# A change to a kernel

A Trainium2 kernel in Tile for eight cores. Each change is traced through the code before it is run; then its result is given, and at the end why.

## The inputs

From the reference program:

~~~python
D_MODEL = 1024
BATCH = 1
SEQ = 1024
DEPTH = 2
GRID_W = 64
CTX_LEN = 256
ROPE_BASE = 10000.0
A_HEADS = 4
A_DQK = D_MODEL // (8 * A_HEADS)
A_DV = 2 * A_DQK
A_WIDTH = A_HEADS * A_DV
A_QK = A_HEADS * 2 * A_DQK
Q_BLOCK = 128
B_HEADS = 4
B_DK = D_MODEL // (4 * B_HEADS)
B_DV = D_MODEL // (4 * B_HEADS)
B_WIDTH = B_HEADS * B_DV
B_QK = B_HEADS * B_DK
RET_CHUNK = 128
RET_LOG_GAMMA = tuple(math.log(1.0 - 2.0 ** (-5 - h)) for h in range(B_HEADS))
C_GROUPS = 4
C_WIDTH = D_MODEL // 4
C_GW = C_WIDTH // C_GROUPS
POOL_WINDOWS = (2, 4, 8, 16)
D_WIDTH = D_MODEL // 4
CONV_K = 31
MIX_WIDTH = A_WIDTH + B_WIDTH + C_WIDTH + D_WIDTH
D_FF = ((8 * D_MODEL + 3 * 256 - 1) // (3 * 256)) * 256
COL_SIZES = (A_QK, A_WIDTH, B_QK, B_WIDTH, A_QK, B_QK, B_WIDTH, B_WIDTH, C_WIDTH, 2 * D_WIDTH)
CTX_COLS = A_QK + A_WIDTH + B_QK + B_WIDTH
IN_COLS = sum(COL_SIZES)
kernel_name = 'hybrid_diffusion_parallel_groups'
_drawn_inputs = setup_float32
def setup_float32(seed: int = 0) -> dict:
    key = jax.random.key(0)
    ks = jax.random.split(key, 28)
    L, D = DEPTH, D_MODEL
    def nrm(k, shape, s):
        return jax.random.normal(k, shape, jnp.float32) * s
    def gain(k, shape):
        return 1.0 + 0.1 * jax.random.normal(k, shape, jnp.float32)
    return {
        'x': nrm(ks[0], (BATCH, SEQ, D), 1.0),
        'c': nrm(ks[1], (BATCH, D), 1.0),
        'ctx': nrm(ks[2], (BATCH, CTX_LEN, D), 1.0),
        'c_ctx': nrm(ks[3], (D,), 1.0),
        'w_ada': nrm(ks[4], (L, D, 6 * D), 0.5 * D ** -0.5),
        'b_ada': nrm(ks[5], (L, 6 * D), 0.02),
        'g_pre_mix': gain(ks[6], (L, D)),
        'g_post_mix': gain(ks[7], (L, D)),
        'g_pre_ffn': gain(ks[8], (L, D)),
        'g_post_ffn': gain(ks[9], (L, D)),
        'w_in': nrm(ks[10], (L, D, IN_COLS), D ** -0.5),
        'w_out': nrm(ks[11], (L, MIX_WIDTH, D), MIX_WIDTH ** -0.5),
        'lam_q1': nrm(ks[12], (L, A_DQK), 0.1),
        'lam_k1': nrm(ks[13], (L, A_DQK), 0.1),
        'lam_q2': nrm(ks[14], (L, A_DQK), 0.1),
        'lam_k2': nrm(ks[15], (L, A_DQK), 0.1),
        'g_subln': gain(ks[16], (L, A_DV)),
        'w_pool': nrm(ks[17], (L, C_GROUPS, C_GW, C_GW), C_GW ** -0.5),
        's_pool': 0.5 + 0.1 * jax.random.normal(ks[18], (L, C_WIDTH), jnp.float32),
        'conv_w': nrm(ks[19], (L, CONV_K, 1, D_WIDTH), CONV_K ** -0.5),
        'conv_b': nrm(ks[20], (L, D_WIDTH), 0.02),
        'conv_ln_g': gain(ks[21], (L, D_WIDTH)),
        'conv_ln_b': nrm(ks[22], (L, D_WIDTH), 0.02),
        'w_conv_out': nrm(ks[23], (L, D_WIDTH, D_WIDTH), D_WIDTH ** -0.5),
        'w_ffn_gate': nrm(ks[24], (L, D, D_FF), D ** -0.5),
        'w_ffn_up': nrm(ks[25], (L, D, D_FF), D ** -0.5),
        'w_ffn_down': nrm(ks[26], (L, D_FF, D), D_FF ** -0.5),
    }
def setup_float32(seed=0):
    import zlib
    import numpy as np
    out = dict(_drawn_inputs(seed))
    spreads = {}
    factors = {'lam_q1': 26.857,
     'lam_k1': 5.361,
     'lam_q2': 8.0,
     'lam_k2': 200.0,
     'conv_b': 8.0,
     'conv_ln_g': 2.724,
     'conv_ln_b': 35.899,
     'g_subln': 3.816,
     's_pool': 3.522}
    for name, (base, spread) in spreads.items():
        noise = np.random.default_rng([zlib.crc32(name.encode()), seed]).standard_normal(out[name].shape)
        drawn = base * np.exp(spread * noise) if base else spread * noise
        out[name] = jnp.asarray(drawn.astype(out[name].dtype))
    for name, factor in factors.items():
        out[name] = (out[name] * factor).astype(out[name].dtype)
    return out
def setup_inputs():
    return {k: jnp.asarray(v).astype(jnp.bfloat16) for k, v in setup_float32(0).items()}
~~~

## The kernel

This version passes the check below. Parts that the changes do not touch are left out, as marked.

~~~python
import math
import numpy as np
import concourse.bass as bass
import concourse.tile as tile
from concourse import mybir
F32 = mybir.dt.float32
BF16 = mybir.dt.bfloat16
ALU = mybir.AluOpType
ACTF = mybir.ActivationFunctionType
AX = mybir.AxisListType
RG = [list(range(8))]
P = 128
KT = 8
TL = 128
TC = 32
# ... lines 16 to 25 left out
def _tables():
    f = np.zeros((8, P, F_N), np.float32)
    b = np.zeros((8, P, B_N), np.float32)
    def rope(d, t):
        nf = d // 4
        inv = np.float32(10000.0) ** (-np.arange(nf, dtype=np.float32) / np.float32(nf))
        row = (t // 64).astype(np.float32)
        col = (t % 64).astype(np.float32)
        ang = np.concatenate([row[:, None] * inv, col[:, None] * inv], -1)
# ... lines 35 to 41 left out
    for r in range(8):
# ... lines 43 to 52 left out
        cc = np.arange(128)[None]
        j = np.arange(128)
        if bwd:
            dt = np.where(m >= cc, np.exp(lg * np.maximum(m - cc, 0)), 0.0)
            dq = np.exp(lg * (128.0 - j))
            we = np.exp(lg * j)
        else:
            dt = np.where(cc >= m, np.exp(lg * np.maximum(cc - m, 0)), 0.0)
            dq = np.exp(lg * (j + 1.0))
            we = np.exp(lg * (127.0 - j))
        f[r, :, F_DT:F_DT + 128] = dt * 0.125 / dq[None]
        f[r, :, F_WE + bwd] = we * 0.125
        f[r, :, F_CD] = math.exp(lg * 128)
        f[r, :, F_EPS] = 4e-6 / (dq * dq)
        f[r, :, F_HM + r % 2] = 1.0
        i16 = np.arange(16)
        for g, w in enumerate(WINS):
            b[r, :, B_BC + g * 128:B_BC + (g + 1) * 128] = band(w, 1024, t, t)
            b[r, 0:16, B_BH + g * 128:B_BH + (g + 1) * 128] = band(w, 1024, r * 128 - 16 + i16, t)
            b[r, 16:32, B_BH + g * 128:B_BH + (g + 1) * 128] = band(w, 1024, r * 128 + 128 + i16, t)
            for sg in range(2):
                t0 = sg * 128 + 16 * r
                rs = 16 * sg
                co = B_BX + g * 32 + 16 * sg
                b[r, 96 + rs:112 + rs, co:co + 16] = band(w, 256, t0 + i16, t0 + i16)
                for base, dt_ in ((32, -16), (64, 16)):
                    src = t0 + dt_
                    if 0 <= src < 256:
                        row = base + 16 * (src // 128)
                        b[r, row:row + 16, co:co + 16] = band(w, 256, src + i16, t0 + i16)
        b[r, 0:16, B_SEL:B_SEL + 16] = np.eye(16)
        b[r, 16:32, B_SEL + 16:B_SEL + 32] = np.eye(16)
        for sg in range(2):
            t0 = sg * 128 + 16 * r
            co = B_SEL + 32 + 48 * sg
            b[r, 96 + 16 * sg:112 + 16 * sg, co + 16:co + 32] = np.eye(16)
            for base, dt_, k_ in ((32, -16, 0), (64, 16, 32)):
                src = t0 + dt_
                if 0 <= src < 256:
                    row = base + 16 * (src // 128)
                    b[r, row:row + 16, co + k_:co + k_ + 16] = np.eye(16)
    return f, _bf16(b)
def kernel(tc: tile.TileContext, ins: dict, outs: list) -> None:
    nc = tc.nc
    V, S, G, T = nc.vector, nc.scalar, nc.gpsimd, nc.tensor
    out = outs[0]
    ftab, btab = _tables()
    ftab_d = nc.inline_tensor(ftab, name="ftab")
    btab_d = nc.inline_tensor(btab, name="btab")
    ident_d = nc.inline_tensor(_bf16(np.eye(P)), name="identb")
    identf_d = nc.inline_tensor(np.eye(P, dtype=np.float32), name="identf")
    pid = nc.sync.partition_id()
    pidv = nc.vector.partition_id()
    pidg = nc.gpsimd.partition_id()
    from contextlib import ExitStack
    with ExitStack() as es:
        es.enter_context(nc.allow_low_precision(reason="bf16 operands"))
# ... lines 110 to 116 stand in the diff
        def pss(shape, dt=F32):
            return ps.tile(shape, dt, name="s", tag="s", bufs=3)
        ENG = {mybir.EngineType.PE, mybir.EngineType.DVE, mybir.EngineType.Activation, mybir.EngineType.SP}
        def after(inst, dep):
            tc.add_manual_dep(inst.ins, dep.ins.name, mybir.DependencyInfo(mybir.DependencyClass.Sync, mybir.DependencyReason.DATA), reason="stream gate")
        def exp_set():
            S.activation(out=dume[:], in_=dum[:], func=ACTF.Exp)
        startup = tc.manual_schedule(engines=ENG)
        startup.__enter__()
        dum = per.tile([P, 1], F32, name="dum")
        dume = per.tile([P, 1], F32, name="dume")
        V.memset(dum[:], 0.0)
        exp_set()
        cs_raw = per.tile([P, 2, KT], BF16, name="cs_raw")
        nc.sync.dma_start(out=cs_raw[:, 0, :], in_=ins["c"][:, :].rearrange("o (p k) -> p (o k)", k=KT))
        nc.sync.dma_start(out=cs_raw[:, 1, :], in_=ins["c_ctx"][:].rearrange("(p k) -> p k", k=KT))
        def wtile(name):
            return wp.tile([P, 4096], BF16, name=name, tag="w")
        wada = [ins["w_ada"][l].rearrange("(p k) c -> p k c", k=KT) for l in range(2)]
        wa = wtile("wa0")
        wa0 = wa[:, 0:2048].rearrange("p (k c) -> p k c", k=KT)
        nc.sync.dma_start(out=wa0, in_=wada[0][:, :, bass.ds(pid * 256, 256)])
        brow = per.tile([1, 1536], BF16, name="brow")
        nc.sync.dma_start(out=brow[:, 0:256], in_=ins["b_ada"][0:1, bass.ds(pid * 256, 256)])
        x_sb = wk.tile([P, 1024], BF16, name="x_sb", tag="x")
        nc.sync.dma_start(out=x_sb[:], in_=ins["x"][0])
        c_sb = wk.tile([TC, 1024], BF16, name="c_sb", tag="c")
        for b in range(2):
            nc.sync.dma_start(out=c_sb[16 * b:16 * b + 16, :], in_=ins["ctx"][0, bass.ds(pid * 16 + 128 * b, 16), :])
        ident = per.tile([P, P], BF16, name="ident")
        nc.scalar.dma_start(out=ident[:], in_=ident_d[:, :])
        identf = per.tile([P, P], F32, name="identf")
        VOFF = {}
        vrow = per.tile([16, P], BF16, name="vrow")
        vrow2 = per.tile([64, P], BF16, name="vrow2")
        o = 0
        vlist = []
        for nm_, n in (("g_pre_mix", 8), ("g_post_mix", 8), ("g_pre_ffn", 8), ("g_post_ffn", 8),
                       ("conv_b", 2), ("conv_ln_g", 2), ("conv_ln_b", 2), ("s_pool", 2)):
            VOFF[nm_] = (o, n)
            vlist.append((nm_, o, n))
            o += 2 * n
        def vcol(nm_, l, i=0, n=1):
            o_, w_ = VOFF[nm_]
            return vt[:, o_ + w_ * l + i:o_ + w_ * l + i + n]
        cw_raw = per.tile([31, 2, 256], BF16, name="cw_raw")
        nc.scalar.dma_start(out=cw_raw[:], in_=ins["conv_w"][:, :, :, :].rearrange("l k o c -> k l (o c)"))
        ones = per.tile([P, P], BF16, name="ones")
        V.memset(ones[:], 1.0 / 1024)
        ones4 = per.tile([P, 1], BF16, name="ones4")
        V.memset(ones4[:], 1.0 / 256)
        zer = per.tile([1, 640], BF16, name="zer")
        V.memset(zer[:], 0.0)
        one2 = per.tile([1, 2], BF16, name="one2")
        V.memset(one2[:], 1.0)
        pdv = per.tile([P, 8], BF16, name="pdv")
        pdg = per.tile([P, 8], BF16, name="pdg")
        V.tensor_copy(out=pdv[:, 0:4], in_=ones[:, bass.ds((pidv % 2) * 4 + 2, 4)])
        V.tensor_copy(out=pdv[:, 4:5], in_=ones[:, bass.ds(pidv % 2, 1)])
        cs = per.tile([P, KT, 2], BF16, name="cs")
        cth = per.tile([P, KT, 2], F32, name="cth")
        csv = cs_raw[:].rearrange("p v k -> p k v")
        S.activation(out=cth[:], in_=csv, func=ACTF.Tanh, scale=0.5)
        V.tensor_scalar(out=cth[:], in0=cth[:], scalar1=0.5, scalar2=0.5, op0=ALU.mult, op1=ALU.add)
        V.tensor_tensor(out=cs[:], in0=cth[:], in1=csv, op=ALU.mult)
        nc.scalar.dma_start(out=identf[:], in_=identf_d[:, :])
        for nm_, o, n in vlist[:1]:
            nc.scalar.dma_start(out=vrow[o:o + 2 * n, :], in_=ins[nm_][:, :].rearrange("l (r q) -> (l r) q", q=P))
        def mod_mm(w_ap, n, bo, dst):
            pm = psm([2, 512])
            T.matmul(pm[:, 0:n], one2[:], brow[:, bo:bo + n], start=True, stop=False)
            for k in range(KT):
                T.matmul(pm[:, 0:n], cs[:, k, :], w_ap[:, k, :], start=False, stop=(k == KT - 1))
            return S.copy(out=dst, in_=pm[:, 0:n])
        cw = per.tile([P, 2, 2, 31], BF16, name="cw")
        def small_vecs():
            pv = psm([P, 4, 32], BF16)
            for l in range(2):
                for c_ in range(2):
                    T.transpose(pv[:, 2 * l + c_, 0:31], cw_raw[:, l, 128 * c_:128 * c_ + 128], ident[0:31, 0:31])
            V.tensor_scalar(out=cw[:].rearrange("p l c k -> p (l c) k"), in0=pv[:, :, 0:31], scalar1=0.5, scalar2=None, op0=ALU.mult)
        def build_diag(l, pieces=((0, 16), (16, 31))):
            dg = [wk.tile([P, 31, P], BF16, name="diag", tag="diag", bufs=2) for _ in range(2)]
            def piece(c_, j0, j1):
                V.tensor_tensor(out=dg[c_][:, j0:j1, :], in0=ident[:].unsqueeze(1).to_broadcast([P, j1 - j0, P]),
                                in1=cw[:, l, c_, j0:j1].unsqueeze(2).to_broadcast([P, j1 - j0, P]), op=ALU.mult)
            return dg, [lambda c_=c_, a=a, b=b: piece(c_, a, b) for c_ in range(2) for a, b in pieces]
        diag, diag_pieces = build_diag(0)
        def dg_small():
            small_vecs()
            diag_pieces[0]()
            diag_pieces[1]()
        mrow0 = per.tile([2, 256], F32, name="mrow0")
        dg_small()
        mod0 = mod0c = mod_mm(wa0, 256, 0, mrow0[:])
        mall0 = wk.tile([16, 2, P], F32, name="mall0", tag="A")
        with tc.collective(replica_groups=RG, shared_outs=[mall0[:]], sems=1) as cc:
            (rs,) = cc.sems
            inc = cc.remote_dma_broadcast_einops(mall0[:], mrow0[:], remote_sem=rs, repeat="R v (t q) -> S (R t) v q", sizes={"t": 2})
            cc.wait_inc(rs, inc, acquire=[mall0[:]])
        pg0 = G.tensor_copy(out=pdg[:, 0:1], in_=ones[:, bass.ds(pidg + 1, 1)])
        G.tensor_copy(out=pdg[:, 1:2], in_=ones[:, bass.ds((pidg + 7) % 8, 1)])
        G.tensor_copy(out=pdg[:, 2:3], in_=ones[:, bass.ds((pidg + 1) % 8, 1)])
        after(pg0, mod0c)
        def load_in(l, j0=0, j1=6, gate=None, split=False):
            res = []
            wi = ins["w_in"][l].rearrange("(k p) c -> p k c", p=P)
            for j in range(j0, j1):
                n = 512 if j < 5 else 256
                t_ = wtile(f"win{l}_{j}")
                ap = t_[:, 0:8 * n].rearrange("p (k c) -> p k c", k=KT)
                if split:
                    nc.sync.dma_start(out=ap[:, 0:4], in_=wi[:, 0:4, 512 * j:512 * j + n])
                    ins_ = nc.sync.dma_start(out=ap[:, 4:8], in_=wi[:, 4:8, 512 * j:512 * j + n])
                else:
                    ins_ = nc.sync.dma_start(out=ap, in_=wi[:, :, 512 * j:512 * j + n])
                if gate is not None:
                    after(ins_, gate)
                    gate = None
                res.append(ap)
            return res
        def load_rows(nm, l, nkt, step=4, gate=None):
            res = []
            w = ins[nm][l].rearrange("(k p) c -> p k c", p=P)
            for k0 in range(0, nkt, step):
                n = min(step, nkt - k0)
                t_ = wtile(f"{nm}{l}_{k0}")
                ap = t_[:, 0:n * 1024].rearrange("p (k c) -> p k c", k=n)
                ins_ = nc.sync.dma_start(out=ap, in_=w[:, k0:k0 + n, :])
                if gate is not None:
                    after(ins_, gate)
                    gate = None
                res += [ap[:, i, :] for i in range(n)]
            return res
        def load_gu(l):
            res = {"g": [], "u": []}
            wg = ins["w_ffn_gate"][l].rearrange("(k p) c -> p k c", p=P)
            wu = ins["w_ffn_up"][l].rearrange("(k p) c -> p k c", p=P)
            for c0 in range(0, DFF, 512):
                n = min(512, DFF - c0)
                for key, w in (("g", wg), ("u", wu)):
                    t_ = wtile(f"{key}{l}_{c0}")
                    ap = t_[:, 0:8 * n].rearrange("p (k c) -> p k c", k=KT)
                    nc.sync.dma_start(out=ap, in_=w[:, :, c0:c0 + n])
                    res[key] += [ap[:, :, 128 * i:128 * i + 128] for i in range(n // 128)]
            return res
        ft = per.tile([P, F_N], F32, name="ft")
        bt = per.tile([P, B_N], BF16, name="bt")
        wa1 = []
        def load_ada(i, gate=None):
            l, c0, n, o = ((0, 2048, 512, 256), (1, 0, 256, 768), (1, 2048, 512, 1024))[i]
            t_ = wtile(f"wa{l}_{c0}")
            ap = t_[:, 0:8 * n].rearrange("p (k c) -> p k c", k=KT)
            d = nc.sync.dma_start(out=ap, in_=wada[l][:, :, bass.ds(pid * n + c0, n)])
            if gate is not None:
                after(d, gate)
            nc.sync.dma_start(out=brow[:, o:o + n], in_=ins["b_ada"][l:l + 1, bass.ds(pid * n + c0, n)])
            wa1.append((ap, n, o))
        w_in0 = load_in(0, 0, 1, gate=mod0, split=True)
        nc.sync.dma_start(out=ft[:], in_=ftab_d[bass.ds(pid, 1), :, :].rearrange("o p f -> (o p) f"))
        nc.sync.dma_start(out=bt[:], in_=btab_d[bass.ds(pid, 1), :, :].rearrange("o p f -> (o p) f"))
        load_ada(0)
        w_in0 += load_in(0, 1, 3)
        for nm_, o, n in vlist[1:]:
            nc.sync.dma_start(out=vrow2[o - 16:o - 16 + 2 * n, :], in_=ins[nm_][:, :].rearrange("l (r q) -> (l r) q", q=P))
        w45 = load_in(0, 5, 6) + load_in(0, 4, 5) + load_in(0, 3, 4)
        w_in0 += w45[::-1]
        lamr = per.tile([P, 4, 2, 32], BF16, name="lamr")
        gsr = per.tile([P, 2, 64], BF16, name="gsr")
        wpl = per.tile([P, 2, 2, P], BF16, name="wpl")
        G.memset(wpl[:], 0.0)
        wco = per.tile([P, 2, 2, 256], BF16, name="wco")
        for i, nm_ in enumerate(("lam_q1", "lam_k1", "lam_q2", "lam_k2")):
            nc.sync.dma_start(out=lamr[:, i, :, :].rearrange("p l d -> p (l d)"),
                              in_=ins[nm_][:, :].rearrange("l d -> (l d)").unsqueeze(0).partition_broadcast(P))
        nc.sync.dma_start(out=gsr[:].rearrange("p l d -> p (l d)"),
                          in_=ins["g_subln"][:, :].rearrange("l d -> (l d)").unsqueeze(0).partition_broadcast(P))
        for par in range(2):
            nc.sync.dma_start(out=wpl[64 * par:64 * par + 64, :, :, 64 * par:64 * par + 64],
                              in_=ins["w_pool"][:, par::2].rearrange("l a c e -> c l a e"))
        nc.sync.dma_start(out=wco[:].rearrange("p l t e -> p (l t) e"), in_=ins["w_conv_out"][:, :, :].rearrange("l (t p) e -> p (l t) e", p=P))
        def late_loads(gate):
            load_ada(1, gate)
            load_ada(2)
        mrow1 = per.tile([2, 1280], F32, name="mrow1")
        mch0 = per.tile([32, 2, P], F32, name="mch0")
        mch1 = per.tile([48, 2, P], F32, name="mch1")
        mo = [0]
        mbox = {}
        def mod2_piece(h):
            ap, n, bo = wa1[0]
            if h == 0:
                mbox["pm"] = psm([2, 512])
                T.matmul(mbox["pm"][:, 0:n], one2[:], brow[:, bo:bo + n], start=True, stop=False)
            pm = mbox["pm"]
            for k in range(4 * h, 4 * h + 4):
                T.matmul(pm[:, 0:n], cs[:, k, :], ap[:, k, :], start=False, stop=(k == KT - 1))
            if h == 0:
                return
            mrd = S.copy(out=mrow1[:, mo[0]:mo[0] + n], in_=pm[:, 0:n])
            mo[0] += n
            wa1.pop(0)
            for ch, a, b, t_ in ((mch0, 0, 512, 4), (mch1, 512, 1280, 6)):
                if mo[0] == b:
                    with tc.collective(replica_groups=RG, shared_outs=[ch[:]], sems=1) as cc:
                        (rs,) = cc.sems
                        inc = cc.remote_dma_broadcast_einops(ch[:], mrow1[:, a:b], remote_sem=rs, repeat="R v (t q) -> S (R t) v q", sizes={"t": t_})
                        cc.wait_inc(rs, inc, acquire=[ch[:]])
        vt = per.tile([P, 80], F32, name="vt")
        hlb = per.tile([P, 2, 4], F32, name="hlb")
        nlam = per.tile([P, 2], F32, name="nlam")
        gsub = per.tile([P, 2, 64], F32, name="gsub")
        def vt_vecs():
            pv = psm([P, 1024], BF16)
            T.transpose(pv[:, 0:16], vrow[:], ident[0:16, 0:16])
            V.tensor_copy(out=vt[:, 0:16], in_=pv[:, 0:16])
        def vt_vecs2():
            pv = psm([P, 1024], BF16)
            T.transpose(pv[:, 0:64], vrow2[:], ident[0:64, 0:64])
            V.tensor_copy(out=vt[:, 16:80], in_=pv[:, 0:64])
        def hlb_vecs():
            for l in range(2):
                V.tensor_scalar(out=hlb[:, l, 0:2], in0=vcol("conv_ln_g", l, 0, 2), scalar1=0.5, scalar2=None, op0=ALU.mult)
                V.tensor_scalar(out=hlb[:, l, 2:4], in0=vcol("conv_ln_b", l, 0, 2), scalar1=0.5, scalar2=None, op0=ALU.mult)
        def lam_vecs():
            lmp = per.tile([P, 2, 2, 32], F32, name="lmp")
            lsum = per.tile([P, 2, 2], F32, name="lsum")
            for a_ in range(2):
                V.tensor_tensor(out=lmp[:, a_], in0=lamr[:, 2 * a_], in1=lamr[:, 2 * a_ + 1], op=ALU.mult)
            V.tensor_reduce(out=lsum[:].rearrange("p a l -> p (a l)"), in_=lmp[:].rearrange("p a l d -> p (a l) d"), axis=AX.X, op=ALU.add)
            S.activation(out=lsum[:], in_=lsum[:], func=ACTF.Exp)
            V.tensor_tensor(out=nlam[:], in0=lsum[:, 1, :], in1=lsum[:, 0, :], op=ALU.subtract)
            for l in range(2):
                li = 0.8 - 0.6 * math.exp(-0.3 * l)
                V.tensor_scalar(out=nlam[:, l:l + 1], in0=nlam[:, l:l + 1], scalar1=-li, scalar2=None, op0=ALU.add)
                V.tensor_scalar(out=gsub[:, l, :], in0=gsr[:, l, :], scalar1=1.0 - li, scalar2=None, op0=ALU.mult)
        hT = per.tile([P, KT, 160], F32, name="hT")
        pxs = [pss([P, 4, P], BF16) for _ in range(2)]
        for k in range(KT):
            T.transpose(pxs[k // 4][:, k % 4, :], x_sb[:, 128 * k:128 * k + 128], ident[:])
        pc_ = psm([P, KT, TC], BF16)
        for k in range(KT):
            T.transpose(pc_[:, k, :], c_sb[:, 128 * k:128 * k + 128], ident[0:TC, 0:TC])
        for half in range(2):
            V.tensor_copy(out=hT[:, 4 * half:4 * half + 4, 0:TL], in_=pxs[half][:])
        S.copy(out=hT[:, :, TL:160], in_=pc_[:])
        diag_pieces[2]()
        mv = per.tile([P, 2, 48, 2], F32, name="mv")
        def mod_T():
            pm = pss([P, 2, 16])
            for v in range(2):
                T.transpose(pm[:, v, :], mall0[:, v, :], identf[0:16, 0:16])
                V.tensor_copy(out=mv[:, 0, 0:16, v], in_=pm[:, v, :])
        amod = per.tile([P, 2, 2, KT, 2], F32, name="amod")
        gmod = per.tile([P, 2, 2, KT, 2], F32, name="gmod")
        def mk_a(l, which):
            cvec = mv[:, l, 8 + 24 * which:16 + 24 * which, :]
            V.tensor_scalar(out=amod[:, l, which], in0=cvec, scalar1=1.0, scalar2=None, op0=ALU.add)
            g_ = vcol(("g_pre_mix", "g_pre_ffn")[which], l, 0, 8).unsqueeze(2).to_broadcast([P, KT, 2])
            V.tensor_tensor(out=amod[:, l, which], in0=amod[:, l, which], in1=g_, op=ALU.mult)
        def mk_g(l, which):
            gv = mv[:, l, 16 + 24 * which:24 + 24 * which, :]
            g_ = vcol(("g_post_mix", "g_post_ffn")[which], l, 0, 8).unsqueeze(2).to_broadcast([P, KT, 2])
            V.tensor_tensor(out=gmod[:, l, which], in0=gv, in1=g_, op=ALU.mult)
# ... lines 381 to 402 left out
        for t_ in rsts:
            V.memset(t_[:], 1.0)
        rsi = [0]
        def rstd_parts(sq, n, TT, eps, wc, alloc, slow=False, hot=False):
# ... lines 407 to 410 left out
            def warm(n):
                if not hot:
                    return
                if not wt:
                    wt.append(pss([P, 512]))
# ... lines 416 to 502 left out
        def rope_evac(src, nb, half, co, si, dst, E):
            d = 2 * half
            xb = wk.tile([P, 256], BF16, name="rxb", tag="rxb", bufs=2)
            S.copy(out=xb[:], in_=src)
# ... lines 507 to 509 left out
            t1 = wk.tile([P, 256], BF16, name="rt1", tag="rt1", bufs=2)
            t2 = wk.tile([P, 256], BF16, name="rt2", tag="rt2", bufs=2)
            t2v = t2[:].rearrange("p (n h f) -> p n h f", h=2, f=half)
            E.tensor_tensor(out=t1[:].rearrange("p (n d) -> p n d", d=d), in0=x3, in1=bt[:, co:co + d].unsqueeze(1).to_broadcast([P, nb, d]), op=ALU.mult)
            for h in range(2):
                E.tensor_tensor(out=t2v[:, :, h, :], in0=x4[:, :, 1 - h, :], in1=sb[:, h, :].unsqueeze(1).to_broadcast([P, nb, half]), op=ALU.mult)
            E.tensor_tensor(out=dst, in0=t1[:].rearrange("p (h f) -> p h f", f=64), in1=t2[:].rearrange("p (h f) -> p h f", f=64), op=ALU.add)
# ... lines 517 to 524 left out
        for l in range(2):
# ... lines 526 to 529 left out
            sendc = wk.tile([TC, 8, 384], BF16, name="sendc", tag="C")
# ... lines 531 to 536 left out
            def ctx_chunks(js, alloc):
                pm = alloc([P, 512])
                for k in range(KT):
                    for i, j in enumerate(js):
                        n = 512 if j < 5 else 256
                        T.matmul(pm[32 * i:32 * i + 32, 0:n], u[:, k, TL:160], w_in[j][:, k, :],
                                 start=(k == 0), stop=(k == KT - 1), tile_position=(0, 32 * i))
                return [pm[32 * i:32 * i + 32, :] for i in range(len(js))]
            def hf64(ap):
                return ap.rearrange("p (h f) -> p h f", f=64)
            def center(src, dst, np_, tg):
                m4 = wk.tile([P, 4], F32, name=tg, tag=tg, bufs=1)
# ... lines 549 to 558 left out
            S.copy(out=sv[:, :, 0, NVA:NVA + 64], in_=hf64(p0[:, 256:512]))
            rope_evac(p1[:, 0:256], 4, 32, B_COSB, B_SINB, sv[:, :, 0, NKB:NKB + 64], G)
            center(p1[:, 256:512], sv[:, :, 0, NVB:NVB + 64], P, "mv4")
            S.copy(out=scv[:, :, 0, NKA:NKA + 64], in_=hf64(pc[0][:, 0:256]))
            S.copy(out=scv[:, :, 0, NKB:NKB + 64], in_=hf64(pc[1][:, 0:256]))
            center(pc[1][:, 256:512], scv[:, :, 0, NVB:NVB + 64], TC, "mvc")
            if last:
                G.memset(scv[:, :, 0, 0:NKA], 0.0)
            else:
                S.copy(out=scv[:, :, 0, NQA:NQA + 64], in_=hf64(pc[2][:, 0:256]))
                S.copy(out=scv[:, :, 0, NQB:NQB + 64], in_=hf64(pc[2][:, 256:512]))
            S.copy(out=scv[:, :, 0, NVA:NVA + 64], in_=hf64(pc[0][:, 256:512]))
# ... lines 571 to 575 left out
            gate = wk.tile([P, 512], BF16, name="gate", tag="gate", bufs=1)
            gatec = wk.tile([TC, 512], BF16, name="gatec", tag="gatec", bufs=1)
            gth = wk.tile([P, 512], F32, name="gth", tag="x")
            with tc.collective(replica_groups=RG, shared_outs=[recv[:]], sems=1) as cc:
                (rs,) = cc.sems
                i1 = cc.remote_dma_broadcast_einops(recv[:, 2:10, 0:384], send[:], remote_sem=rs, rearrange="R p S f -> S p R f")
                i2 = cc.remote_dma_broadcast_einops(recv[:, 0:2, 0:384], sendc[:], remote_sem=rs,
                                                    rearrange="R (b p) S f -> S (R p) b f", sizes={"b": 2})
                cc.wait_inc(rs, i1 + i2, acquire=[recv[:]])
# ... lines 585 to 597 left out
            S.copy(out=hp[:, 256:512], in_=p4[:, 0:256])
# ... lines 599 to 602 left out
            if not last:
                pc2 = ctx_chunks([4, 5, 3], psm)
                thc = wk.tile([TC, 256], F32, name="thc", tag="thc", bufs=1)
                S.activation(out=thc[:], in_=pc2[1][:, 0:256], func=ACTF.Tanh, scale=0.5)
                V.scalar_tensor_tensor(out=hx[96:128, 0:256], in0=thc[:], scalar=1.0, in1=pc2[0][:, 256:512], op0=ALU.add, op1=ALU.mult)
                S.copy(out=hx[96:128, 256:512], in_=pc2[0][:, 0:256])
                S.activation(out=gth[0:TC], in_=pc2[2], func=ACTF.Tanh, scale=0.5)
                gc_ins = V.scalar_tensor_tensor(out=gatec[:], in0=gth[0:TC], scalar=1.0, in1=pc2[2], op0=ALU.add, op1=ALU.mult)
            with tc.collective(replica_groups=RG, shared_outs=[edge[:]], sems=1) as cc:
                (rs,) = cc.sems
                tot = cc.remote_dma_broadcast_einops(EE[0:16, 2:10, :], hp[112:128, :], remote_sem=rs, repeat="R p f -> S p R f")
                tot += cc.remote_dma_broadcast_einops(EE[16:32, 0:8, :], hp[0:16, :], remote_sem=rs, repeat="R p f -> S p R f")
                if not last:
                    tot += cc.remote_dma_broadcast_einops(EC[:, 0:8, :], hx[96:128, :], remote_sem=rs, repeat="R p f -> S p R f")
                cc.wait_inc(rs, tot, acquire=[edge[:]])
# ... lines 618 to 626 left out
            def gate_fin():
                V.scalar_tensor_tensor(out=gate[:], in0=gth[:], scalar=1.0, in1=gb["p"][:], op0=ALU.add, op1=ALU.mult)
# ... lines 629 to 632 left out
            kws = wk.tile([P, 2, 1280], BF16, name="kws", tag="C")
# ... lines 634 to 636 left out
            qsel = recv[:, bass.ds((pidv % 2) * 4 + 2, 4), NQA:NQA + 64]
            qpv = qpad[:].rearrange("p n (c w) -> p n c w", c=2)
            V.tensor_copy(out=qpv[:, 0:4, :, 0:32], in_=qsel.rearrange("p n (c d) -> p n c d", c=2))
            if not last:
                V.tensor_copy(out=qpv[:, 4:5, :, 0:32],
                              in_=recv[:, bass.ds(pidv % 2, 1), NQA:NQA + 64].rearrange("p n (c d) -> p n c d", c=2))
            c_halo = [G.tensor_copy(out=hx[0:32], in_=EE[:, bass.ds(pidg + 1, 1), :].rearrange("p o f -> p (o f)"))]
            if not last:
                c_halo.append(G.tensor_copy(out=hx[32:64], in_=EC[:, bass.ds((pidg + 7) % 8, 1), :].rearrange("p o f -> p (o f)")))
                c_halo.append(G.tensor_copy(out=hx[64:96], in_=EC[:, bass.ds((pidg + 1) % 8, 1), :].rearrange("p o f -> p (o f)")))
# ... lines 647 to 652 left out
            w_out = load_rows("w_out", l, 8, gate=c_halo[-1])
# ... lines 654 to 669 left out
            S.copy(out=qATm[:, 0:nqb], in_=pq_[:, 0:nqb])
            S.copy(out=kATs[0][0:32, 0:640], in_=pkc[0][0:32, 0:5].rearrange("p b t -> p (b t)"))
# ... lines 672 to 677 left out
            qAT2 = wk.tile([P, 5, P], BF16, name="qAT2", tag="qAT2", bufs=1)
# ... lines 679 to 693 left out
            def qfin(bl):
# ... lines 695 to 697 left out
                S.copy(out=qAT2[:, bl[0]:bl[0] + 2], in_=pq[:, 0:2])
                if len(bl) > 2:
                    S.copy(out=qAT2[:, 4:5], in_=pq[:, 2:3])
            send2 = wk.tile([P, 8, P], BF16, name="send2", tag="send2", bufs=1)
            send2c = wk.tile([P, 2, P], BF16, name="send2c", tag="send2c", bufs=1)
            def zinit(t_, n):
                T.matmul(t_, zer[0:1, 0:P], zer[0:1, 0:n], start=True, stop=False, skip_group_check=True)
            class Attn:
# ... lines 706 to 710 left out
                def exp(self, j, ctx=False):
# ... lines 712 to 715 left out
                    for i in range(2):
                        kb = 2 * j + i
                        for c_ in range(2):
                            T.matmul(sp[:, c_, w * i:w * i + w], kATs[c_][64 * c_:64 * c_ + 64, 128 * kb:128 * kb + 128],
                                     qAT2[64 * c_:64 * c_ + 64, b0:b0 + nb, :].rearrange("p b t -> p (b t)"), start=True, stop=True)
# ... lines 721 to 760 left out
            def ret_tr(dst, col, b0, b1):
# ... lines 762 to 765 left out
                S.copy(out=dst[:, b0:b1], in_=pt[0:64, 0:n])
            st = wk.tile([64, 10, 64], F32, name="st", tag="sq", bufs=1)
            stm = wk.tile([64, 2, 10, 64], BF16, name="stm", tag="u", bufs=1)
            def ret_pk():
# ... lines 770 to 774 left out
                S.copy(out=st[:, 0, :], in_=pk[0:64, 0, :])
                S.copy(out=pks[:, 1:9], in_=pk[0:64, 1:9, :])
# ... lines 777 to 815 left out
            win = wk.tile([P, 2, 256], BF16, name="win", tag="win", bufs=1)
# ... lines 817 to 824 left out
            def c_win():
# ... lines 826 to 831 left out
                S.copy(out=win[:], in_=pw[:])
            def c_diag(c_, j0, j1, ctx):
# ... lines 834 to 836 left out
                for j in range(j0, j1):
                    if ctx:
                        T.matmul(pcv[:, c_, TL:160], diag[c_][:, j, :],
                                 win[:, c_, 160:256].rearrange("p (b s) -> p b s", b=2)[:, :, 1 + j:17 + j],
                                 start=(j == 0), stop=(j == 30))
                    else:
                        T.matmul(pcv[:, c_, 0:TL], diag[c_][:, j, :], win[:, c_, 1 + j:1 + j + TL], start=(j == 0), stop=(j == 30))
# ... lines 844 to 846 left out
            def c_center():
                pm = psm([P, 2, 160])
                for e in range(2):
                    for c_ in range(2):
                        T.matmul(pm[:, e, 0:nq], ctr[:, 0 if e == c_ else 1, :], cbb[:, c_, 0:nq], start=(c_ == 0), stop=(c_ == 1))
                S.activation(out=sqc[:, :, 0:nq], in_=pm[:, :, 0:nq], func=ACTF.Square)
                S.copy(out=xc[:, :, 0:nq], in_=pm[:, :, 0:nq])
# ... lines 854 to 873 left out
            def p_band():
# ... lines 875 to 883 left out
                S.copy(out=dT[:, :, 0:nq], in_=pp[:, :, 0:nq])
            def p_mix():
                py = psm([P, 2, 160])
                for t_ in range(2):
                    T.matmul(py[:, t_, 0:nq], wpl[:, l, t_, :], dT[:, t_, 0:nq], start=True, stop=True)
                    S.activation(out=yT[:, 4 + t_, 0:nq], in_=py[:, t_, 0:nq], func=ACTF.Copy, scale=vcol("s_pool", l, t_))
            fill = []
            for c_ in range(2):
                for j0 in range(0, 31, 8):
                    fill.append(lambda c_=c_, j0=j0: c_diag(c_, j0, min(31, j0 + 8), False))
                if not last:
                    fill.append(lambda c_=c_: c_diag(c_, 0, 31, True))
# ... lines 896 to 934 left out
            qfin([0, 1] if last else [0, 1, 4])
            ret_tr(qBT, NQB, 6 if last else 5, 10)
            fl(1)
            maxblk(2, 1)
            pts = [A0.exp(0)]
            fl(e)
            maxblk(3, 0)
            A0.start()
            pts.append(A0.exp(1))
            fl(e)
            A0.pv(0, pts[0])
            maxblk(3, 1)
            pts.append(A0.exp(2))
            fl(e)
            ret_stm()
            A0.pv(1, pts[1])
            qneg(2, 2)
            pts.append(A0.exp(3))
            ret_sc(*groups[0])
            qfin([2, 3])
            pts.append(A0.exp(4))
            A0.pv(2, pts[2])
            p0 = A1.exp(0)
            for g_ in groups[1:]:
                ret_sc(*g_)
            A0.pv(3, pts[3])
            p1 = A1.exp(1)
            A0.pv(4, pts[4])
            if not last:
                pC = A0.exp(0, True)
                A0.pv(0, pC, True)
            A0.out1()
            p2 = A1.exp(2)
            fl(99)
            A0.out1b()
            p3_ = A1.exp(3)
            A1.start()
            A1.pv(0, p0)
            p4 = A1.exp(4)
            yr, yms, ysq = ret_out()
            c_bias()
            A1.pv(1, p1)
            ret_ms(yms, ysq)
            A0.out2()
            A1.pv(2, p2)
            c_center()
            A1.pv(3, p3_)
            A1.pv(4, p4)
            A1.out1()
            c_rstd()
            A1.out1b()
            ret_out2(yr, yms)
            A1.out2()
            c_mul()
            p_band()
            if l == 0:
                mv_prep0()
            recv2 = wk.tile([P, 8, P], BF16, name="recv2", tag="recv2")
            ro = [recv2[:]]
            if not last:
                recv2c = per.tile([TC, 8, P], BF16, name="recv2c")
                ro.append(recv2c[:])
            with tc.collective(replica_groups=RG, shared_outs=ro, sems=1) as cc:
                (rs,) = cc.sems
                tot = cc.remote_dma_broadcast_einops(recv2[:], send2[:], remote_sem=rs, rearrange="R p S f -> S p R f")
                if not last:
                    tot += cc.remote_dma_broadcast_einops(recv2c[:], send2c[:], remote_sem=rs, rearrange="R (S p) b f -> S (b p) R f", sizes={"p": 16})
                cc.wait_inc(rs, tot, acquire=ro)
            mgroups = [(0, 3), (3, 3), (6, 2)]
            bks = []
            def half_proj(g, ks=(4, 5, 6, 7)):
                if ks[0] == 4:
                    bks.append((pss if g == 2 else psm)([P, 3, 160]))
                bk, (m0, n) = bks[g], mgroups[g]
                if ks[0] == 4:
                    zinit(bk[:, 0:n, :].rearrange("p a b -> p (a b)"), 160 * n)
                for k in ks:
                    for i in range(n):
                        T.matmul(bk[:, i, 0:nq], w_out[k][:, 128 * (m0 + i):128 * (m0 + i) + 128], yT[:, k, 0:nq], start=False, stop=False, skip_group_check=True)
            def combine(np_, rv, gt, tg):
                yab = wk.tile([P, 512], BF16, name=tg, tag=tg, bufs=1)
                t1 = wk.tile([P, 2, 4, 64], BF16, name="ct", tag="ct", bufs=1)
                rr = rv.rearrange("p (h c) f -> p h c f", c=2)
                sl = slice(0, np_)
                V.tensor_tensor(out=yab[sl, 0:256].rearrange("p (h f) -> p h f", f=64), in0=rr[:, :, 0, 0:64], in1=rr[:, :, 1, 0:64], op=ALU.add)
                for c_ in range(2):
                    V.tensor_tensor(out=t1[sl, c_], in0=rr[:, :, c_, 64:128], in1=hf64(gt[:, 256 * c_:256 * c_ + 256]), op=ALU.mult)
                V.tensor_tensor(out=yab[sl, 256:512].rearrange("p (h f) -> p h f", f=64), in0=t1[sl, 0], in1=t1[sl, 1], op=ALU.add)
                if np_ == P:
                    c_silu()
                    p_mix()
                pt = pss([P, 4, P], BF16)
                for k in range(4):
                    T.transpose(pt[:, k, 0:np_], yab[sl, 128 * k:128 * k + 128], ident[sl, 0:np_])
                return pt
            pt = combine(P, recv2[:], gate[:], "yab")
            V.tensor_copy(out=yT[:, 0:4, 0:TL], in_=pt[:, :, 0:TL])
            half_proj(0, (4, 5))
            half_proj(1, (4, 5))
            c_pw2()
            half_proj(0, (6, 7))
            half_proj(1, (6, 7))
            half_proj(2)
            if not last:
                pt = combine(TC, recv2c[:], gatec[:], "yabc")
                S.copy(out=yT[:, 0:4, TL:160], in_=pt[:, :, 0:TC])
            def proj_post(which, kts, lhs, rhs, bks, want_sq, firsts, hot):
                yg = wk.tile([P, KT, 160], F32, name="yg", tag="tmpn", bufs=1)
                sq = wk.tile([P, KT, 160], BF16, name="sq", tag="sq", bufs=1)
                for bk, (m0, n) in zip(bks, mgroups):
                    for i in range(n):
                        for kk_, k in enumerate(kts):
                            T.matmul(bk[:, i, 0:nq], lhs[k][:, 128 * (m0 + i):128 * (m0 + i) + 128], rhs[:, k, 0:nq],
                                     start=(firsts and kk_ == 0), stop=(kk_ == len(kts) - 1), skip_group_check=not firsts)
                    post_evac(l, which, nq, bk, m0, n, yg, sq, None)
                mm, fin = rstd_s(sq, KT, nq, hot=hot)
                for k in range(KT):
                    mm(k)
                return post_fin(l, nq, yg, fin, want_sq)
            sq2 = proj_post(0, (0, 1, 2, 3), w_out, yT, bks, True, False, last)
            if l == 0:
                mod2_piece(0)
                mod2_piece(1)
                mod2_piece(0)
            u2 = norm_mod(l, 1, nq, sq2, hot=last)
            if l == 0:
                mod2_piece(1)
            if l == 0:
                diag, diag_pieces = build_diag(1)
                for f_ in diag_pieces:
                    f_()
            act = wk.tile([P, FT, 160], BF16, name="act", tag="A", bufs=1)
            for f0 in range(0, FT, 3):
                n = min(3, FT - f0)
                pg = pss([P, 2, 512])
                if f0 == 0:
                    for gi in range(2):
                        zinit(pg[:, gi, 0:480], 480)
# ... lines 1073 to 1102 left out
        with tc.collective(replica_groups=RG, shared_outs=[oalls[0][:], oalls[1][:]], sems=2) as cc:
            incs = [cc.remote_dma_broadcast_einops(oalls[hf][:], ot[:, 512 * hf:512 * hf + 512], remote_sem=cc.sems[hf], repeat="R p f -> S p R f") for hf in range(2)]
            for hf in range(2):
                cc.wait_inc(cc.sems[hf], incs[hf], acquire=[oalls[hf][:]])
        for hf in range(2):
            nc.sync.dma_start(out=out[0].rearrange("(r p) f -> p r f", p=P)[:, :, 512 * hf:512 * hf + 512], in_=oalls[hf][:])
~~~

## The check

Each version is built for the chip and then run in the instruction-level simulator with its race detector on. The run must end, and the outputs must be finite and agree with the reference within bounds. A version can fail by a data race, a semaphore race, a deadlock, NaN or inf, wrong values, a read of memory that it has not written, or a refusal by the build. The simulator fills memory that was never written with NaN and refuses most reads of bytes that still belong to an earlier tile. Tile gives a tile its slot at its first write; tiles of one tag take their slots in the order in which the code first writes them, while other ready work may be reordered; a deadlock over slots is found when the kernel is built. The race detector takes semaphore waits and drains, with what follows from them, as order. Queue order serves between TensorE's matmuls and transposes, except in the row-tile case below; on another engine it does not order a compute instruction's write after an earlier compute instruction's read, whatever the distance. It also counts as data races, when nothing orders them, two engines on one PSUM bank and 32-partition quadrant, reads included; two matmuls from different row tiles of one tiling mode into one bank and quadrant; and two Pool instructions in which different Q7 cores both read or both write the same 16 partitions, the cores being counted from each operand's start partition. A wait on an engine's compute instruction covers its earlier compute instructions. Most reads of SBUF or PSUM bytes last written under another tensor's name are refused, padding included.

## Change 1, to the kernel above

~~~diff
--- before.py
+++ after.py
@@ -110,7 +110,7 @@
         es.enter_context(nc.allow_non_contiguous_dma(reason="small tables"))
         per = es.enter_context(tc.tile_pool(name="per", bufs=1))
         wk = es.enter_context(tc.tile_pool(name="wk", bufs=1))
-        wp = es.enter_context(tc.tile_pool(name="wp", bufs=8))
+        wp = es.enter_context(tc.tile_pool(name="wp", bufs=14))
         ps = es.enter_context(tc.psum_pool(name="ps", bufs=2))
         def psm(shape, dt=F32):
             return ps.tile(shape, dt, name="m", tag="m", bufs=2)
~~~

### Trace

1. The diff has one hunk. The pool `wp` goes from `bufs=8` to `bufs=14`. It touches only tag `"w"`, through `wp.tile([P, 4096], BF16, name=name, tag="w")`. No semaphore, PSUM tag (`m`, `s`), shape, index or instruction is altered.

2. Slot arithmetic. One `w` slot is 4096 x 2 = 8192 bytes per partition. Eight slots take 65536 bytes and fourteen take 114688, a growth of 49152. The Trainium skill's SBUF page gives 224 KiB active per partition and about 208 KiB usable after the DMA scratch, which is 212992 bytes. All four pools are entered on one `ExitStack`, so `per`, `wk` and `wp` exist together. Can the rest fit in what is then left of that, about 98,100 bytes?

3. Pool `per`, each name its own slot, padded to 32 bytes. A tile on one partition still reserves its bytes on all of them.
 - Eleven tiles of at most 32 bytes (`dum`, `dume`, `cs_raw`, `ones4`, `one2`, `pdv`, `pdg`, `cs`, `hlb`, `nlam`, `lsum`): 352. `cth`: 64.
 - `brow` 3072, `ident` 256, `identf` 512, `vrow` and `vrow2` 512, `cw_raw` 1024, `ones` 256, `zer` 1280, `cw` 256, `mrow0` 1024: 8192.
 - `lamr` 512, `gsr` 256, `wpl` 1024, `wco` 2048, `mrow1` 5120, `mch0` and `mch1` 2048: 11008.
 - `vt` 320, `gsub` 512, `lmp` 512, `hT` 8 x 160 x 4 = 5120, `mv` 768, `amod` and `gmod` 512, `recv2c` 2048: 9792.
 The sum is 29408. `B_N` and `F_N` are left out, but `bt` holds at least 512 + 512 + 128 + 128 columns (bands, halo bands, context bands, selectors), 2560 bytes, and `ft` at least 128 floats, 512 bytes. The floor is 32480.

4. Pool `wk`, by printed tag, taking the largest printed tile.
 - `x` 2048, `c` 2048, `diag` 31 x 128 x 2 = 7936 in two bufs = 15872: 19968.
 - `A`: `act` is 22 x 160 x 2 = 7040, because D_FF = 2816. `C`: `sendc` is 8 x 384 x 2 = 6144. Running 33152.
 - `rxb`, `rt1`, `rt2` at 512 x 2 bufs each: 3072. `gate`, `gatec`, `thc`: 3072. Running 39296.
 - `qAT2` 1280, `send2` 2048, `send2c` 512, `sq` 2560, `u` 2560, `win` 1024, `recv2` 2048: 12032. Running 51328.
 - `yab`, `yabc`, `ct` 3072, `tmpn` (`yg`) 5120. The floor is 59520.

5. The printed floor is 32480 + 59520 = 92000. With the new `wp` it is 206688, which leaves about 6,100 bytes. With eight slots it was 157536, which leaves about 55,300 for unprinted allocations, so the floor agrees with a kernel that builds.

6. Do the tiles whose allocation is left out need more than about 6,100? Their uses bound them.
 - `EE[0:16, 2:10, :]` receives `hp`, which is 512 columns wide: at least 10 x 512 x 2 = 10240 bytes for `edge`.
 - `recv[:, 2:10, 0:384]`: at least 10 x 384 x 2 = 7680. `recv` is still read at `qsel` after the edge collective, so the two are live together.
 - `kATs[c_][..., 128 * kb:128 * kb + 128]` with kb up to 9: 2560 each, 5120 for two.
 - `yT[:, k, 0:nq]` for k to 7 with nq = 160: 2560.
 - `hp` and `hx`: 1024 each.
 - `send`, the source of eight 384-column pieces, and the results of five `A1.exp` calls, p0 to p4, of which several are held together.
 Could sharing tags hide these? If `recv` reuses `A` it raises that slot by 640, and even an `edge` in `C` raises that one by 4096: 4736. `kATs`, `hp`, `hx` and `yT` then add up to 9728 more. To stay under about 6,100 almost every hidden tile would have to alias a listed slot. The tags themselves are left out, but that packing is not credible.

7. Would deeper prefetch change order otherwise? The `w` loads are all issued from `nc.sync`, with their `after(...)` gates unchanged. More slots remove waits for releases and add none, so no new slot cycle appears. PSUM use is unchanged. No race follows from this hunk.

8. Weighing: the only fault is space. The printed tiles already reach about 202 KiB of 208, and the hidden but bounded ones pass the limit by a clear margin. Allocation precedes any simulation, so a refusal for lack of SBUF is the first thing to be met. The remaining doubt is the left-out tags.

Verdict before the run: the build refuses it (chance of passing: 5 in 100).

### Result

The version was refused by the build.

~~~text
ValueError: Not enough space for pool "wp" with 112 kb per partition, max_allocated=0 in MemoryType.SB. There was 65.40625 kb per partition left
Pool allocated at kernel.py:129
~~~

## Why change 1 failed

Another version passed the same check. Against the failing version (the hunks that bear on the fault; 2 others are left out):

~~~diff
--- before.py
+++ after.py
@@ -110,7 +110,7 @@
         es.enter_context(nc.allow_non_contiguous_dma(reason="small tables"))
         per = es.enter_context(tc.tile_pool(name="per", bufs=1))
         wk = es.enter_context(tc.tile_pool(name="wk", bufs=1))
-        wp = es.enter_context(tc.tile_pool(name="wp", bufs=14))
+        wp = es.enter_context(tc.tile_pool(name="wp", bufs=10))
         ps = es.enter_context(tc.psum_pool(name="ps", bufs=2))
         def psm(shape, dt=F32):
             return ps.tile(shape, dt, name="m", tag="m", bufs=2)
@@ -136,8 +136,8 @@
         wa = wtile("wa0")
         wa0 = wa[:, 0:2048].rearrange("p (k c) -> p k c", k=KT)
         nc.sync.dma_start(out=wa0, in_=wada[0][:, :, bass.ds(pid * 256, 256)])
-        brow = per.tile([1, 1536], BF16, name="brow")
-        nc.sync.dma_start(out=brow[:, 0:256], in_=ins["b_ada"][0:1, bass.ds(pid * 256, 256)])
+        brow0 = wa[0:1, 2048:2304]
+        nc.sync.dma_start(out=brow0, in_=ins["b_ada"][0:1, bass.ds(pid * 256, 256)])
         x_sb = wk.tile([P, 1024], BF16, name="x_sb", tag="x")
         nc.sync.dma_start(out=x_sb[:], in_=ins["x"][0])
         c_sb = wk.tile([TC, 1024], BF16, name="c_sb", tag="c")
@@ -206,9 +206,9 @@
             small_vecs()
             diag_pieces[0]()
             diag_pieces[1]()
-        mrow0 = per.tile([2, 256], F32, name="mrow0")
+        mrow0 = wk.tile([2, 256], F32, name="mrow0", tag="gate", bufs=1)
         dg_small()
-        mod0 = mod0c = mod_mm(wa0, 256, 0, mrow0[:])
+        mod0 = mod0c = mod_mm(wa0, 256, brow0, mrow0[:])
         mall0 = wk.tile([16, 2, P], F32, name="mall0", tag="A")
         with tc.collective(replica_groups=RG, shared_outs=[mall0[:]], sems=1) as cc:
             (rs,) = cc.sems
@@ -298,7 +303,6 @@
         def late_loads(gate):
             load_ada(1, gate)
             load_ada(2)
-        mrow1 = per.tile([2, 1280], F32, name="mrow1")
         mch0 = per.tile([32, 2, P], F32, name="mch0")
         mch1 = per.tile([48, 2, P], F32, name="mch1")
         mo = [0]
@@ -306,21 +310,25 @@
         def mod2_piece(h):
             ap, n, bo = wa1[0]
             if h == 0:
+                if mo[0] in (0, 512):
+                    mbox["row"] = wk.tile([2, 768], F32, name="mrow1", tag="C")
                 mbox["pm"] = psm([2, 512])
-                T.matmul(mbox["pm"][:, 0:n], one2[:], brow[:, bo:bo + n], start=True, stop=False)
+                T.matmul(mbox["pm"][:, 0:n], one2[:], bo, start=True, stop=False)
             pm = mbox["pm"]
             for k in range(4 * h, 4 * h + 4):
                 T.matmul(pm[:, 0:n], cs[:, k, :], ap[:, k, :], start=False, stop=(k == KT - 1))
             if h == 0:
                 return
-            mrd = S.copy(out=mrow1[:, mo[0]:mo[0] + n], in_=pm[:, 0:n])
+            mrow1 = mbox["row"]
+            o0 = mo[0] - (512 if mo[0] >= 512 else 0)
+            S.copy(out=mrow1[:, o0:o0 + n], in_=pm[:, 0:n])
             mo[0] += n
             wa1.pop(0)
             for ch, a, b, t_ in ((mch0, 0, 512, 4), (mch1, 512, 1280, 6)):
                 if mo[0] == b:
                     with tc.collective(replica_groups=RG, shared_outs=[ch[:]], sems=1) as cc:
                         (rs,) = cc.sems
-                        inc = cc.remote_dma_broadcast_einops(ch[:], mrow1[:, a:b], remote_sem=rs, repeat="R v (t q) -> S (R t) v q", sizes={"t": t_})
+                        inc = cc.remote_dma_broadcast_einops(ch[:], mrow1[:, 0:b - a], remote_sem=rs, repeat="R v (t q) -> S (R t) v q", sizes={"t": t_})
                         cc.wait_inc(rs, inc, acquire=[ch[:]])
         vt = per.tile([P, 80], F32, name="vt")
         hlb = per.tile([P, 2, 4], F32, name="hlb")
@@ -989,10 +997,10 @@
             p_band()
             if l == 0:
                 mv_prep0()
-            recv2 = wk.tile([P, 8, P], BF16, name="recv2", tag="recv2")
+            recv2 = wk.tile([P, 8, P], BF16, name="recv2", tag="x")
             ro = [recv2[:]]
             if not last:
-                recv2c = per.tile([TC, 8, P], BF16, name="recv2c")
+                recv2c = wk.tile([TC, 8, P], BF16, name="recv2c", tag="c")
                 ro.append(recv2c[:])
             with tc.collective(replica_groups=RG, shared_outs=ro, sems=1) as cc:
                 (rs,) = cc.sems
@@ -1012,8 +1020,8 @@
                     for i in range(n):
                         T.matmul(bk[:, i, 0:nq], w_out[k][:, 128 * (m0 + i):128 * (m0 + i) + 128], yT[:, k, 0:nq], start=False, stop=False, skip_group_check=True)
             def combine(np_, rv, gt, tg):
-                yab = wk.tile([P, 512], BF16, name=tg, tag=tg, bufs=1)
-                t1 = wk.tile([P, 2, 4, 64], BF16, name="ct", tag="ct", bufs=1)
+                yab = wk.tile([P, 512], BF16, name=tg, tag="win" if tg == "yab" else "thc", bufs=1)
+                t1 = wk.tile([P, 2, 4, 64], BF16, name="ct", tag="qAT2", bufs=1)
                 rr = rv.rearrange("p (h c) f -> p h c f", c=2)
                 sl = slice(0, np_)
                 V.tensor_tensor(out=yab[sl, 0:256].rearrange("p (h f) -> p h f", f=64), in0=rr[:, :, 0, 0:64], in1=rr[:, :, 1, 0:64], op=ALU.add)
~~~

The line `wp = es.enter_context(tc.tile_pool(name="wp", bufs=14))` asks for fourteen slots of `[P, 4096]` BF16. Each slot is 8192 bytes per partition, so the pool needs 114688 bytes, the message's 112 kb. The message says that 65.40625 kb, or 66976 bytes, were left, so the request is 47712 bytes over. Eight slots take 65536, which is why the kernel before the change built, with 1440 bytes to spare.

The rule comes from the message: a pool is reserved whole, as slots times slot size, and is refused when the rest of SBUF is smaller.

The repair cures it. `bufs=10` needs 81920 bytes, 14944 more than were left. The printed hunks free 16384:
- `brow` 3072. Its first 256 columns now lie in the `w` slot of `wa0`; where the bias rows of `load_ada` go is not printed, and an `n` of 512 fills its whole slot.
- `mrow0` 1024, moved to tag `gate`.
- `mrow1` 5120, moved to tag `C`.
- `recv2` and `recv2c` 2048 each, moved to tags `x` and `c`.
- `yab`, `yabc` and `ct` 1024 each, moved to tags `win`, `thc` and `qAT2`.

Each new tile is no larger than the printed tile of the tag it joins, so those slots do not grow, and 1440 bytes again remain if the two hunks left out allocate nothing. The repair fits ten slots, not the fourteen first asked for.

On a chip. The build refuses this version, so no program exists and nothing reaches a chip.

The trace in hindsight. Steps 5 and 6 decided it: the printed floor of 32480 + 59520 = 92000 bytes plus 114688 gives 206688, and the tiles bounded by their uses pass the about 6,100 bytes then left. Recounting the tiles gives the same sums.

Step 6 rested partly on left-out tags, calling the needed packing "not credible"; the result settles that doubt, since only 66976 bytes remained for `wp`. Against the skill's approximate 208 KiB, everything else takes about 146016 bytes, some 54016 above the trace's floor. Step 7's finding that no race or slot cycle follows is not run for this version.

To carry over. When a change raises `bufs` on a pool of large tiles, multiply the new count by the slot's bytes and compare it with what the other pools leave, bounding tiles whose allocation is left out by the index ranges used on them.
